# A change to a kernel

A Trainium2 kernel in Tile. Each change is traced through the code before it is run; then its result is given, and at the end why.

## The inputs

From the reference program:

~~~python
D_MODEL = 1024
BATCH = 1
SEQ = 2048
DEPTH = 1
GRID_W = 64
CTX_LEN = 256
N_MIXERS = 4
D_FF = 4 * D_MODEL
N_MOD = 6
EPS = 1e-6
CONV_W = 3
HG_HEAD_DIM = 128
HG_HEADS = D_MODEL // HG_HEAD_DIM
HG_CHUNK = 32
S5_GROUP = 16
S5_GROUPS = D_MODEL // S5_GROUP
S5_STATE = 64
S5_DT_MIN = 1e-3
S5_DT_MAX = 1e-1
NA_HEADS = 16
NA_HEAD_DIM = D_MODEL // NA_HEADS
NA_ROWS = 8
NA_COLS = 16
NA_STRIP = 2 * NA_COLS
kernel_name = 'hybrid_interleaved_dit_block'
_drawn_inputs = setup_inputs
def setup_inputs(seed: int = 0) -> dict:
    key = jax.random.key(seed)
    keys = iter(jax.random.split(key, 32))
    f32 = jnp.float32
    def normal(shape, std):
        return jax.random.normal(next(keys), shape, f32) * std
    n_a, n_b, n_c, n_d = (_layers_of(m) for m in range(N_MIXERS))
    d = D_MODEL
    lam_shape = (n_c, 2, S5_GROUPS, S5_STATE)
    return {
        'x': normal((BATCH, SEQ, d), 1.0),
        'c': normal((BATCH, d), 1.0),
        'ctx': normal((BATCH, CTX_LEN, d), 1.0),
        'c_ctx': normal((d,), 1.0),
        'ada_w': normal((DEPTH, d, N_MOD * d), 0.5 * d ** -0.5),
        'ada_b': normal((DEPTH, N_MOD * d), 0.02),
        'norm_gains': 1.0 + normal((DEPTH, 4, d), 0.02),
        'mlp_w_in': normal((DEPTH, d, D_FF), d ** -0.5),
        'mlp_w_out': normal((DEPTH, D_FF, d), D_FF ** -0.5),
        'sc_w_in': normal((n_a, d, 3 * d), d ** -0.5),
        'sc_conv': normal((n_a, CONV_W, d), CONV_W ** -0.5),
        'sc_w_out': normal((n_a, d, d), d ** -0.5),
        'hg_w_in': normal((n_b, d, 5 * d), d ** -0.5),
        'hg_lower_bound': normal((DEPTH, d), 0.1),
        'hg_norm': 1.0 + normal((n_b, d), 0.02),
        'hg_w_out': normal((n_b, d, d), d ** -0.5),
        's5_lam_re': -0.5 + normal(lam_shape, 0.01),
        's5_lam_im': math.pi * jnp.arange(S5_STATE, dtype=f32) + normal(lam_shape, 0.01),
        's5_log_dt': jax.random.uniform(next(keys), (n_c, 2, S5_GROUPS), f32,
                                        math.log(S5_DT_MIN), math.log(S5_DT_MAX)),
        's5_b_re': normal((n_c, S5_GROUPS, S5_STATE, S5_GROUP), (2 * S5_GROUP) ** -0.5),
        's5_b_im': normal((n_c, S5_GROUPS, S5_STATE, S5_GROUP), (2 * S5_GROUP) ** -0.5),
        's5_c_re': normal((n_c, 2, S5_GROUPS, S5_GROUP, S5_STATE), (2 * S5_STATE) ** -0.5),
        's5_c_im': normal((n_c, 2, S5_GROUPS, S5_GROUP, S5_STATE), (2 * S5_STATE) ** -0.5),
        's5_d': normal((n_c, d), 1.0),
        's5_w_glu': normal((n_c, d, 2 * d), d ** -0.5),
        'na_w_qkv': normal((n_d, d, 3 * d), d ** -0.5),
        'na_rpb': normal((n_d, NA_HEADS, 2 * NA_ROWS - 1, 2 * NA_COLS - 1), 0.1),
        'na_w_out': normal((n_d, d, d), d ** -0.5),
    }
def setup_inputs(seed=0):
    import zlib
    import numpy as np
    out = dict(_drawn_inputs(seed))
    spreads = {}
    factors = {'norm_gains': 3.828}
    for name, (base, spread) in spreads.items():
        noise = np.random.default_rng([zlib.crc32(name.encode()), seed]).standard_normal(out[name].shape)
        drawn = base * np.exp(spread * noise) if base else spread * noise
        out[name] = jnp.asarray(drawn.astype(out[name].dtype))
    for name, factor in factors.items():
        out[name] = (out[name] * factor).astype(out[name].dtype)
    return out
~~~

## The kernel

This version passes the check below.

~~~python
from contextlib import ExitStack
import numpy as _np
import concourse.bass as bass
import concourse.tile as tile
from concourse import mybir
from concourse._compat import with_exitstack
F32 = mybir.dt.float32
F32R = mybir.dt.float32r
AF = mybir.ActivationFunctionType
ALU = mybir.AluOpType
P = 128
D = 1024
SEQ = 2048
DFF = 4096
KT = D // P
TB = 512
NB = SEQ // TB
FC = 512
NCH = DFF // FC
FB = FC // P
EPS = 1e-6
@with_exitstack
def conv_block_kernel(ctx: ExitStack, tc: tile.TileContext, xt, c, cols, ada, w_first, w_sci, w_sco, w_in, w_out,
                      out):
    nc = tc.nc
    const = ctx.enter_context(tc.tile_pool(name="const", bufs=1))
    work = ctx.enter_context(tc.tile_pool(name="work", bufs=2))
    psum = ctx.enter_context(tc.tile_pool(name="psum", bufs=1, space=bass.MemoryType.PSUM))
    dram = ctx.enter_context(tc.tile_pool(name="dram", bufs=1, space=bass.MemoryType.DRAM))
    def sbuf(shape, dtype, tag, bufs, name):
        return work.tile(shape, dtype, tag=tag, bufs=bufs, name=name)
    def act_tile(name, dtype=F32R):
        return sbuf([P, TB], dtype, "act", 32, name)
    def tmp_tile(name, dtype=F32):
        return sbuf([P, TB], dtype, "tmp", 5, name)
    def stat_tile(name, dtype=F32):
        return sbuf([P, TB], dtype, "st", 5, name)
    def pair_tile(name):
        return sbuf([P, 2, TB], F32, "x", 4, name)
    def row_tile(name):
        return sbuf([P, TB], F32, "rb", 3, name)
    def y_pair(name):
        return sbuf([P, 2, TB], F32, "yt", KT, name)
    def y_tiles(name):
        pairs = [y_pair(f"{name}_{i}") for i in range(KT // 2)]
        return [t[:, s] for t in pairs for s in range(2)]
    def gh_tile(name, dtype=F32R):
        return sbuf([P, 2, TB], dtype, "gh", 8, name)
    def acc_bank(name):
        return psum.tile([P, TB], F32, tag="acc", bufs=6, name=name)
    def tp_bank(name):
        return psum.tile([P, TB], F32, tag="tp", bufs=2, name=name)
    def load_pair(src, name, tile=pair_tile):
        t = tile(name)
        nc.sync.dma_start(t, src)
        return t
    hbuf = [[dram.tile([P, 2, TB], F32, name=f"h{q}_{i}") for i in range(KT // 2)] for q in range(NB)]
    rbuf = [dram.tile([P, TB], F32, name=f"r{q}") for q in range(NB)]
    c_sb = sbuf([P, D], F32, "gh", 8, "c_sb")
    nc.sync.dma_start(c_sb, bass.AP(tensor=c.tensor, offset=c.offset, ap=[[0, P], [1, D]]))
    xt0 = [load_pair(xt[0, i], f"xt0_{i}") for i in range(KT // 2)]
    cols_sb = const.tile([P, 13, KT], F32, name="cols_sb")
    nc.sync.dma_start(cols_sb, cols)
    gain_sb, adab_sb, convw_sb = cols_sb[:, 0:4], cols_sb[:, 4:10], cols_sb[:, 10:13]
    onesf = const.tile([P, P], F32, name="onesf")
    nc.vector.memset(onesf, 1.0)
    zeros = tmp_tile("zeros")
    nc.vector.memset(zeros, 0.0)
    ones = const.tile([P, P], F32R, name="ones")
    nc.vector.tensor_copy(ones, onesf)
    silu = y_pair("silu").rearrange("p s n -> p (s n)")
    nc.scalar.activation(silu, c_sb, AF.Sigmoid)
    nc.vector.tensor_mul(silu, silu, c_sb)
    root_warm = const.tile([P, 1], F32, name="root_warm")
    nc.scalar.activation(root_warm, silu[:, 0:1], AF.Abs_reciprocal_sqrt)
    sb1 = const.tile([P, 2, KT], F32, name="sb1")
    nc.vector.tensor_scalar(sb1, adab_sb[:, 1:5:3, :], 1.0, None, op0=ALU.add)
    mods = const.tile([P, 6, KT], F32, name="mods")
    sh1, sc1, G2, sh2, sc2, G5 = (mods[:, m] for m in range(6))
    ucarry = const.tile([P, KT, 3], F32, name="ucarry")
    warm = acc_bank("warm")
    for i in range(5):
        nc.tensor.matmul(warm, onesf, zeros, start=True, stop=True)
    def split(dst_hi, dst_lo, src, eng=nc.vector):
        nc.scalar.copy(dst_hi, src)
        eng.tensor_sub(dst_lo, src, dst_hi.bitcast(F32))
    def load_weights(src, name, n=D, eng=nc.vector):
        raw = sbuf([P, D], F32, "wraw", 4, f"{name}_raw")
        nc.sync.dma_start(raw[:, :n], src)
        hi = sbuf([P, D], F32R, "whi", 3, f"{name}_hi")
        lo = sbuf([P, D], F32R, "wlo", 3, f"{name}_lo")
        split(hi[:, :n], lo[:, :n], raw[:, :n], eng)
        return hi, lo
    def terms(lhs, rhs):
        (lh, ll), (rh, rl) = lhs, rhs
        return (lh, rh), (lh, rl), (ll, rh)
    def mm3(ps, lhs, rhs, first, last):
        for i, (l, r) in enumerate(terms(lhs, rhs)):
            nc.tensor.matmul(ps, l, r, start=first and i == 0, stop=last and i == 2)
    def project(w, a, ps, ts=slice(0, TB)):
        for k in range(len(a)):
            s = slice(k * P, (k + 1) * P)
            mm3(ps, (w[0][:, s], w[1][:, s]), (a[k][0][:, ts], a[k][1][:, ts]), k == 0, k == len(a) - 1)
    class RootMean:
        def __init__(self, name, n=TB, apart=0, eng=nc.vector):
            self.name, self.n, self.acc, self.eps = name, n, None, EPS * D / P
            self.left, self.apart, self.eng = apart, None, eng
        def add(self, src):
            self.left -= 1
            sq = stat_tile(f"{self.name}_sq")[:, :self.n]
            nc.scalar.activation(sq, src, AF.Square)
            if self.left == 0:
                self.apart = sq
            elif self.acc is None:
                self.acc = sq
            elif self.eps:
                nc.vector.scalar_tensor_tensor(self.acc, sq, self.eps, self.acc, op0=ALU.add, op1=ALU.add)
                self.eps = 0
            else:
                self.eng.tensor_add(self.acc, self.acc, sq)
        def rows(self):
            name, n = self.name, self.n
            ps = tp_bank(f"{name}_ps")[:, :n]
            hi, lo = stat_tile(f"{name}_hi", F32R)[:, :n], stat_tile(f"{name}_lo", F32R)[:, :n]
            split(hi, lo, self.acc)
            nc.tensor.matmul(ps, ones, hi, start=True, stop=False)
            nc.tensor.matmul(ps, ones, lo, start=False, stop=True)
            return self.rows_of(ps)
        def sums(self):
            ps = tp_bank(f"{self.name}_ps")[:, :self.n]
            nc.tensor.matmul(ps, onesf, self.acc, start=True, stop=False)
            nc.tensor.matmul(ps, onesf, self.apart, start=False, stop=True)
            return ps
        def rows_of(self, ps):
            name, n = self.name, self.n
            v, c = stat_tile(f"{name}_v")[:, :n], stat_tile(f"{name}_c")[:, :n]
            nc.scalar.activation(c, ps, AF.Abs_reciprocal_sqrt, scale=1.0 / D)
            nc.vector.scalar_tensor_tensor(v, ps, -0.5 / D, c, op0=ALU.mult, op1=ALU.mult)
            nc.vector.tensor_mul(v, v, c)
            r = row_tile(f"{name}_r")[:, :n]
            self.last = nc.vector.scalar_tensor_tensor(r, v, 1.5, c, op0=ALU.add, op1=ALU.mult)
            return r
    def scaled(src, k, r, sc, name):
        v = tmp_tile(f"{name}_v")
        return v, nc.vector.scalar_tensor_tensor(v, src, sc[:, k:k + 1], r, op0=ALU.mult, op1=ALU.mult).ins
    def shifted(v, k, sh, name):
        hi, lo = act_tile(f"{name}_hi"), act_tile(f"{name}_lo")
        nc.scalar.activation(hi, v, AF.Identity, bias=sh[:, k:k + 1])
        nc.vector.scalar_tensor_tensor(lo, v, sh[:, k:k + 1], hi.bitcast(F32), op0=ALU.add, op1=ALU.subtract)
        return hi, lo
    def modulated(src, k, r, sc, sh, name):
        return shifted(scaled(src, k, r, sc, name)[0], k, sh, name)
    def mod_sum(m, j, t):
        nc.sync.dma_start(t, ada[m, j])
        nc.vector.scalar_tensor_tensor(t, t, 1.0, silu, op0=ALU.mult, op1=ALU.mult, accum_out=mods[:, m, j:j + 1])
    def mod_tile(j):
        for m in range(2):
            mod_sum(m, j, sbuf([P, D], F32, "gh", 8, f"ada{j}_{m}"))
        s = slice(j, j + 1)
        nc.vector.tensor_add(sh1[:, s], sh1[:, s], adab_sb[:, 0, s])
        nc.vector.scalar_tensor_tensor(sc1[:, s], sc1[:, s], sb1[:, 0, s], gain_sb[:, 0, s], op0=ALU.add, op1=ALU.mult)
    def mod_rest(m):
        for j in range(KT):
            mod_sum(m, j, sbuf([P, D], F32, "wraw", 4, f"adar{m}_{j}"))
            yield
        d = mods[:, m]
        if m == 3:
            nc.vector.tensor_add(d, d, adab_sb[:, 3])
        elif m == 4:
            nc.vector.tensor_add(d, d, sb1[:, 1])
            nc.vector.tensor_mul(d, d, gain_sb[:, 2])
        else:
            nc.vector.tensor_add(d, d, adab_sb[:, m])
            nc.vector.tensor_mul(d, d, gain_sb[:, 1 if m == 2 else 3])
        yield
    gated, parts = {}, {}
    def gate_split(q, j):
        gh, gl = act_tile(f"gh{q}_{j}"), act_tile(f"gl{q}_{j}")
        split(gh, gl, gated.pop((q, j)))
        parts[q, j] = gh, gl
    def gate(q, j, pc, pv, pb):
        cs = tmp_tile(f"cs{q}_{j}")
        nc.scalar.copy(cs, pc)
        n = TB + 3
        u = sbuf([P, n], F32, "cu", 2, f"u{q}_{j}")
        b = sbuf([P, n], F32, "cb", 2, f"b{q}_{j}")
        if q == 0:
            nc.vector.memset(u[:, 0:2], 0.0)
        else:
            nc.vector.tensor_copy(u[:, 0:2], ucarry[:, j, 0:2])
            nc.vector.tensor_copy(b[:, 0:1], ucarry[:, j, 2:3])
        nc.vector.tensor_mul(u[:, 2:2 + TB], cs, pv)
        nc.scalar.copy(b[:, 1:1 + TB], pb)
        lo, hi = (1 if q == 0 else 0), TB
        if q == NB - 1:
            nc.vector.memset(u[:, 2 + TB:3 + TB], 0.0)
            hi = TB + 1
        else:
            nc.vector.tensor_copy(ucarry[:, j, 0:2], u[:, TB:TB + 2])
            nc.vector.tensor_copy(ucarry[:, j, 2:3], b[:, TB:TB + 1])
        t = sbuf([P, n], F32, "ct", 1, f"t{q}_{j}")
        nc.vector.tensor_scalar(t[:, lo:hi], u[:, lo + 1:hi + 1], convw_sb[:, 1, j:j + 1], None, op0=ALU.mult)
        nc.vector.scalar_tensor_tensor(t[:, lo:hi], u[:, lo:hi], convw_sb[:, 0, j:j + 1], t[:, lo:hi],
                                       op0=ALU.mult, op1=ALU.add)
        nc.vector.scalar_tensor_tensor(t[:, lo:hi], u[:, lo + 2:hi + 2], convw_sb[:, 2, j:j + 1], t[:, lo:hi],
                                       op0=ALU.mult, op1=ALU.add)
        if q > 0:
            nc.vector.tensor_mul(gated[q - 1, j][:, TB - 1:TB], t[:, 0:1], b[:, 0:1])
            gate_split(q - 1, j)
        if j % 2 == 0:
            pair = gh_tile(f"g{q}_{j}", F32)
            gated[q, j], gated[q, j + 1] = pair[:, 0], pair[:, 1]
        g = gated[q, j]
        nc.vector.tensor_mul(g[:, 0:hi - 1], t[:, 1:hi], b[:, 1:hi])
    def conv_in(q, a, js=range(KT)):
        for j in js:
            ps = []
            for m in range(3):
                w = load_weights(w_sci[j, m], f"wc{q}_{j}_{m}")
                ps.append(acc_bank(f"c{q}_{j}_{m}"))
                project(w, a, ps[m])
            for _ in range(3):
                next(background, None)
            gate(q, j, *ps)
    def conv_out(q):
        g = [parts.pop((q, k)) for k in range(KT)]
        y, ssy = y_tiles(f"y{q}"), RootMean(f"ry{q}")
        for j in range(KT):
            w = load_weights(w_sco[j], f"wo{q}_{j}")
            ps = acc_bank(f"y{q}_{j}_ps")
            project(w, g, ps)
            nc.scalar.copy(y[j], ps)
            ssy.add(y[j])
        r = ssy.rows()
        ssh = RootMean(f"rh{q}")
        for i in range(KT // 2):
            xr = load_pair(xt[q, i], f"xr{q}_{i}")
            for s in range(2):
                j = 2 * i + s
                nc.vector.scalar_tensor_tensor(y[j], y[j], G2[:, j:j + 1], r, op0=ALU.mult, op1=ALU.mult)
                nc.vector.tensor_add(xr[:, s], y[j], xr[:, s])
                ssh.add(xr[:, s])
            nc.gpsimd.dma_start(hbuf[q][i], xr)
        nc.gpsimd.dma_start(rbuf[q], ssh.rows())
    def mlp_in(ch, a, between=None):
        hid = {q: [] for q in a}
        for f in range(FB):
            w = load_weights(w_in[ch * FB + f], f"wi{min(a)}_{ch}_{f}")
            for q in a:
                name = f"{q}_{ch}_{f}"
                ps = acc_bank(f"hid{name}")
                project(w, a[q], ps)
                r = tmp_tile(f"r{name}")
                nc.scalar.activation(r, ps, AF.Relu)
                s = tmp_tile(f"s{name}")
                nc.vector.tensor_mul(s, r, r)
                h = gh_tile(f"hh{name}")
                split(h[:, 0], h[:, 1], s)
                hid[q].append((h[:, 0], h[:, 1]))
            if f == 0 and between:
                between()
        return hid
    def accumulate(y, ps, ch, ss):
        if ch == 0:
            nc.scalar.copy(y, ps)
        else:
            nc.vector.tensor_add(y, ps, y)
        if ch == NCH - 1:
            ss.add(y)
    def mlp_out(ch, hid, y, ss):
        for i in range(KT // 2):
            w = load_weights(w_out[i, ch], f"wf{min(hid)}_{ch}_{i}")
            for s in range(2):
                j = 2 * i + s
                ws = [t[:, s * FC:(s + 1) * FC] for t in w]
                for q in hid:
                    ps = acc_bank(f"f{q}_{ch}_{j}")
                    project(ws, hid[q], ps)
                    accumulate(y[q][j], ps, ch, ss[q])
    def mlp_finish(q, y, r):
        for i in range(KT // 2):
            hr = load_pair(hbuf[q][i], f"hr{q}_{i}")
            for s in range(2):
                j = 2 * i + s
                nc.vector.scalar_tensor_tensor(y[j], y[j], G5[:, j:j + 1], r, op0=ALU.mult, op1=ALU.mult)
                nc.vector.tensor_add(hr[:, s], y[j], hr[:, s])
            nc.gpsimd.dma_start(out[q, i], hr)
    def finish_shared(q, y, h, r, ts, n):
        m = KT - n
        for j in range(m, KT):
            nc.scalar.activation(y[j][:, ts], y[j][:, ts], AF.Identity, scale=G5[:, j:j + 1])
        with tc.manual_schedule(engines={mybir.EngineType.DVE, mybir.EngineType.Pool}):
            for eng, part in ((nc.gpsimd, range(m, KT)), (nc.vector, range(m))):
                for i in range(part.start, part.stop, 2):
                    js = [j for j in (i, i + 1) if j in part]
                    for j in js:
                        if j >= m:
                            eng.tensor_mul(y[j][:, ts], y[j][:, ts], r)
                        else:
                            eng.scalar_tensor_tensor(y[j][:, ts], y[j][:, ts], G5[:, j:j + 1], r,
                                                     op0=ALU.mult, op1=ALU.mult)
                    for j in js:
                        eng.tensor_add(h[j][:, ts], y[j][:, ts], h[j][:, ts])
                    for j in js:
                        queue = nc.scalar if ts.start and j % 2 else nc.sync
                        queue.dma_start(out[q, j // 2][:, j % 2, ts], h[j][:, ts])
    def mlp_last(ch, a, y):
        q0, q1 = a
        hid = mlp_in(ch, {q0: a[q0]})[q0]
        w = []
        for i in range(KT // 2):
            raw = sbuf([P, D], F32, "wraw", 4, f"wl{i}_raw")
            nc.sync.dma_start(raw, w_out[i, ch])
            for s in range(2):
                hi, lo = act_tile(f"wl{i}_{s}_hi"), act_tile(f"wl{i}_{s}_lo")
                split(hi, lo, raw[:, s * FC:(s + 1) * FC])
                w.append((hi, lo))
        def out_of(q, hid, ss, ts, between=None):
            for j in range(KT):
                ps = acc_bank(f"f{q}_{ch}_{j}_{ts.start}")[:, ts]
                project(w[j], hid, ps, ts)
                accumulate(y[q][j][:, ts], ps, ch, ss)
                if j == 2 and between:
                    between()
        n = TB // 2
        ss = [RootMean(f"rf{q0}"), *(RootMean(f"rf{q1}_{i}", n, KT) for i in range(2))]
        rows = []
        out_of(q0, hid, ss[0], slice(0, TB))
        with tc.manual_schedule(engines={mybir.EngineType.PE}):
            hid = mlp_in(ch, {q1: a[q1]}, lambda: rows.append(ss[0].rows()))[q1]
        h = [load_pair(hbuf[q0][i], f"hr{q0}_{i}") for i in range(KT // 2)]
        finish_shared(q0, y[q0], [h[j // 2][:, j % 2] for j in range(KT)], rows[0], slice(0, TB), KT)
        h = [act_tile(f"hr{q1}_{j}", F32) for j in range(KT)]
        for j in range(KT):
            nc.sync.dma_start(h[j], hbuf[q1][j // 2][:, j % 2])
        out_of(q1, hid, ss[1], slice(0, n))
        with tc.manual_schedule(engines={mybir.EngineType.PE}):
            out_of(q1, hid, ss[2], slice(n, TB), lambda: rows.append(ss[1].rows_of(ss[1].sums())))
            rows.append(ss[2].rows_of(ss[2].sums()))
        finish_shared(q1, y[q1], h, rows[1], slice(0, n), 5)
        finish_shared(q1, y[q1], h, rows[2], slice(n, TB), 3)
    def x_rows(q):
        ss = RootMean(f"rx{q}")
        for i in range(KT // 2):
            t = load_pair(xt[q, i], f"xs{q}_{i}")
            for h in range(2):
                ss.add(t[:, h])
        return ss.rows()
    def a_of(q, r):
        res = []
        for i in range(KT // 2):
            t = load_pair(xt[q, i], f"xt{q}_{i}")
            for h in range(2):
                k = 2 * i + h
                res.append(modulated(t[:, h], k, r, sc1, sh1, f"a{q}_{k}"))
        return res
    def a2_of(q, tile=pair_tile):
        r = row_tile(f"r2_{q}")
        nc.sync.dma_start(r, rbuf[q])
        res = []
        for i in range(KT // 2):
            t = load_pair(hbuf[q][i], f"hm{q}_{i}", tile)
            for s in range(2):
                k = 2 * i + s
                res.append(modulated(t[:, s], k, r, sc2, sh2, f"m{q}_{k}"))
        return res
    background = (s for m in (2, 3, 4, 5) for s in mod_rest(m))
    ps, ss = tp_bank("rx0_ps"), RootMean("rx0")
    for i in range(KT // 2):
        sq = [stat_tile(f"rx0_{i}_{h}") for h in range(2)]
        nc.scalar.activation(sq[0], xt0[i][:, 0], AF.Square)
        if i < KT // 2 - 1:
            nc.scalar.activation(sq[1], xt0[i][:, 1], AF.Square)
        else:
            nc.vector.tensor_mul(sq[1], xt0[i][:, 1], xt0[i][:, 1])
        nc.vector.scalar_tensor_tensor(sq[0], sq[1], ss.eps * 2 / KT, sq[0], op0=ALU.add, op1=ALU.add)
        nc.tensor.matmul(ps, onesf, sq[0], start=i == 0, stop=i == KT // 2 - 1)
    r = ss.rows_of(ps)
    a, ps, first = [], [acc_bank(f"c0_{i}") for i in range(6)], None
    for k in range(KT):
        with tc.issue_after(first) if k else ExitStack():
            mod_tile(k)
        v, ins = scaled(xt0[k // 2][:, k % 2], k, r, sc1, f"a0_{k}")
        first = first or ins
        a.append(shifted(v, k, sh1, f"a0_{k}"))
        w = load_weights(w_first[k], f"w0_{k}", 6 * P, nc.gpsimd)
        for t in range(3):
            for i in range(6):
                s = slice(i * P, (i + 1) * P)
                l, m = terms((w[0][:, s], w[1][:, s]), a[k])[t]
                nc.tensor.matmul(ps[i], l, m, start=k == 0 and t == 0, stop=k == KT - 1 and t == 2)
    for j in range(2):
        gate(0, j, *ps[3 * j:3 * j + 3])
    conv_in(0, a, range(2, 5))
    r = x_rows(1)
    conv_in(0, a, range(5, 7))
    a1 = a_of(1, r)
    conv_in(0, a, range(7, 8))
    for q in range(1, NB):
        a = a1
        conv_in(q, a, range(4))
        if q < NB - 1:
            r = x_rows(q + 1)
        conv_in(q, a, range(4, 8))
        if q < NB - 1:
            a1 = a_of(q + 1, r)
        else:
            for j in range(KT):
                gate_split(q, j)
            a2 = {p: a2_of(p, lambda name: gh_tile(name, F32)) for p in range(2)}
        for _ in background:
            pass
        conv_out(q - 1)
    conv_out(NB - 1)
    for p in range(0, NB, 2):
        blocks = (p, p + 1)
        y = {q: y_tiles(f"f{q}") for q in blocks}
        ss = {q: RootMean(f"rf{q}") for q in blocks}
        for ch in range(NCH):
            if ch == NCH - 1 and p + 2 == NB:
                mlp_last(ch, a2, y)
                break
            if ch == 0:
                hid = {}
                for q in blocks:
                    hid.update(mlp_in(ch, {q: a2[q]}))
            else:
                hid = mlp_in(ch, a2)
            if ch == NCH - 1:
                a2 = {q: a2_of(q) for q in (p + 2, p + 3)}
            mlp_out(ch, hid, y, ss)
        if p + 2 < NB:
            for q in blocks:
                mlp_finish(q, y[q], ss[q].rows())
_INS = ["xt", "c", "cols", "ada", "w_first", "w_sci", "w_sco", "w_in", "w_out"]
def _layout(i):
    sci = i["sc_w_in"][0].reshape(KT, P, 3, KT, P)[:, :, [1, 2, 0]]
    return {
        "xt": i["x"][0].T.reshape(KT // 2, 2, P, NB, TB).transpose(3, 0, 2, 1, 4),
        "c": i["c"],
        "cols": _np.concatenate([i["norm_gains"][0], i["ada_b"][0].reshape(6, D), i["sc_conv"][0]])
                   .reshape(13, KT, P).transpose(2, 0, 1),
        "ada": i["ada_w"][0].T.reshape(6, KT, P, D),
        "w_first": sci[:, :, :, :2].transpose(0, 1, 3, 2, 4).reshape(KT, P, 6 * P),
        "w_sci": sci.transpose(3, 2, 1, 0, 4).reshape(KT, 3, P, D),
        "w_sco": i["sc_w_out"][0].reshape(KT, P, KT, P).transpose(2, 1, 0, 3).reshape(KT, P, D),
        "w_in": i["mlp_w_in"][0].reshape(KT, P, DFF // P, P).transpose(2, 1, 0, 3).reshape(DFF // P, P, D),
        "w_out": i["mlp_w_out"][0].reshape(NCH, FB, P, KT // 2, 2, P).transpose(3, 0, 2, 4, 1, 5)
                  .reshape(KT // 2, NCH, P, 2 * FC),
    }
def kernel(**inputs):
    import concourse.bacc as _bacc
    import concourse.tile as _tile
    from concourse.bass_utils import run_bass_kernel_spmd as _run
    nc = _bacc.Bacc("TRN2", target_bir_lowering=False, num_devices=1, dynamic_dma_scratch_size=1024)
    laid = _layout({k: _np.asarray(v) for k, v in inputs.items()
                    if k in ("x", "c", "ada_w", "ada_b", "norm_gains", "mlp_w_in", "mlp_w_out", "sc_w_in", "sc_conv",
                             "sc_w_out")})
    arrays, args = {}, []
    for name in _INS:
        a = _np.ascontiguousarray(laid[name])
        arrays[f"in_{name}_dram"] = a
        args.append(nc.dram_tensor(f"in_{name}_dram", a.shape, F32, kind="ExternalInput").ap())
    args.append(nc.dram_tensor("out_0_dram", (NB, KT // 2, P, 2, TB), F32, kind="ExternalOutput").ap())
    with _tile.TileContext(nc, schedule_with_timeline_sim=True) as tc:
        conv_block_kernel(tc, *args)
    r = _run(nc, [arrays], core_ids=[0])
    y = _np.asarray(r.results[0]["out_0_dram"])
    return y.transpose(0, 4, 1, 3, 2).reshape(1, SEQ, D)
~~~

## The check

Each version is built for the chip and then run in the instruction-level simulator with its race detector on. The run must end, and the outputs must be finite and agree with the reference within bounds. A version can fail by a data race, a semaphore race, a deadlock, NaN or inf, wrong values, a read of memory that it has not written, or a refusal by the build. The simulator fills memory that was never written with NaN and refuses most reads of bytes that still belong to an earlier tile. Tile gives a tile its slot at its first write; tiles of one tag take their slots in the order in which the code first writes them, while other ready work may be reordered; a deadlock over slots is found when the kernel is built.

## Change 1, to the kernel above

~~~diff
--- before.py
+++ after.py
@@ -15,10 +15,13 @@
 KT = D // P
 TB = 512
 NB = SEQ // TB
-FC = 512
-NCH = DFF // FC
-FB = FC // P
+KP = KT // 2
+NS = NB // 2
+NCH = DFF // D
 EPS = 1e-6
+PRODUCTS = (("a", "11", "11"), ("b", "S1", "T1"), ("a", "S2", "T2"), ("c", "12", "21"), ("a", "S3", "T3"),
+            ("b", "S4", "22"), ("a", "22", "T4"))
+TARGETS = ((0, 0, True), (1, 1, True), (0, 1, True), (0, 0, False), (1, 1, False), (0, 1, False), (1, 0, True))
 @with_exitstack
 def conv_block_kernel(ctx: ExitStack, tc: tile.TileContext, xt, c, cols, ada, w_first, w_sci, w_sco, w_in, w_out,
                       out):
@@ -27,38 +30,46 @@
     work = ctx.enter_context(tc.tile_pool(name="work", bufs=2))
     psum = ctx.enter_context(tc.tile_pool(name="psum", bufs=1, space=bass.MemoryType.PSUM))
     dram = ctx.enter_context(tc.tile_pool(name="dram", bufs=1, space=bass.MemoryType.DRAM))
-    def sbuf(shape, dtype, tag, bufs, name):
-        return work.tile(shape, dtype, tag=tag, bufs=bufs, name=name)
-    def act_tile(name, dtype=F32R):
-        return sbuf([P, TB], dtype, "act", 32, name)
-    def tmp_tile(name, dtype=F32):
-        return sbuf([P, TB], dtype, "tmp", 5, name)
-    def stat_tile(name, dtype=F32):
-        return sbuf([P, TB], dtype, "st", 5, name)
-    def pair_tile(name):
-        return sbuf([P, 2, TB], F32, "x", 4, name)
-    def row_tile(name):
-        return sbuf([P, TB], F32, "rb", 3, name)
-    def y_pair(name):
-        return sbuf([P, 2, TB], F32, "yt", KT, name)
+    bufs = {"ts": 41, "wf": 4, "wr": 7}
+    def sbuf(shape, dtype, tag, n, name):
+        return work.tile(shape, dtype, tag=tag, bufs=n, name=name)
+    def pair(name, tag="ts", dtype=F32):
+        return sbuf([P, 2, TB], dtype, tag, bufs[tag], name)
+    open_pairs = {}
+    def half(kind, name):
+        t = open_pairs.pop(kind, None)
+        if t is not None:
+            return t[:, 1]
+        t = open_pairs[kind] = pair(name)
+        return t[:, 0]
+    def tmp_tile(name):
+        return half("tmp", name)
+    def stat_tile(name):
+        return half("stat", name)
     def y_tiles(name):
-        pairs = [y_pair(f"{name}_{i}") for i in range(KT // 2)]
+        pairs = [pair(f"{name}_{i}") for i in range(KT // 2)]
         return [t[:, s] for t in pairs for s in range(2)]
-    def gh_tile(name, dtype=F32R):
-        return sbuf([P, 2, TB], dtype, "gh", 8, name)
+    def load(src, name, tag="ts"):
+        t = pair(name, tag)
+        nc.sync.dma_start(t, src)
+        return t
+    def dram_pair(name):
+        return dram.tile([P, 2, TB], F32, name=name)
+    def halves(src, name, tag):
+        hi, lo = pair(f"{name}_hi", tag, F32R), pair(f"{name}_lo", tag, F32R)
+        split(hi, lo, src)
+        return hi, lo
+    def flat(t):
+        return t.rearrange("p s n -> p (s n)")
     def acc_bank(name):
         return psum.tile([P, TB], F32, tag="acc", bufs=6, name=name)
     def tp_bank(name):
         return psum.tile([P, TB], F32, tag="tp", bufs=2, name=name)
-    def load_pair(src, name, tile=pair_tile):
-        t = tile(name)
-        nc.sync.dma_start(t, src)
-        return t
-    hbuf = [[dram.tile([P, 2, TB], F32, name=f"h{q}_{i}") for i in range(KT // 2)] for q in range(NB)]
-    rbuf = [dram.tile([P, TB], F32, name=f"r{q}") for q in range(NB)]
-    c_sb = sbuf([P, D], F32, "gh", 8, "c_sb")
+    h_buf = [[dram_pair(f"hb{s}_{k}") for k in range(KT)] for s in range(NS)]
+    r_buf = [dram_pair(f"rb{s}") for s in range(NS)]
+    c_sb = flat(pair("c_sb"))
     nc.sync.dma_start(c_sb, bass.AP(tensor=c.tensor, offset=c.offset, ap=[[0, P], [1, D]]))
-    xt0 = [load_pair(xt[0, i], f"xt0_{i}") for i in range(KT // 2)]
+    xt0 = [load(xt[0, i], f"xt0_{i}") for i in range(KT // 2)]
     cols_sb = const.tile([P, 13, KT], F32, name="cols_sb")
     nc.sync.dma_start(cols_sb, cols)
     gain_sb, adab_sb, convw_sb = cols_sb[:, 0:4], cols_sb[:, 4:10], cols_sb[:, 10:13]
@@ -68,7 +79,7 @@
     nc.vector.memset(zeros, 0.0)
     ones = const.tile([P, P], F32R, name="ones")
     nc.vector.tensor_copy(ones, onesf)
-    silu = y_pair("silu").rearrange("p s n -> p (s n)")
+    silu = flat(pair("silu"))
     nc.scalar.activation(silu, c_sb, AF.Sigmoid)
     nc.vector.tensor_mul(silu, silu, c_sb)
     root_warm = const.tile([P, 1], F32, name="root_warm")
@@ -85,10 +96,8 @@
         nc.scalar.copy(dst_hi, src)
         eng.tensor_sub(dst_lo, src, dst_hi.bitcast(F32))
     def load_weights(src, name, n=D, eng=nc.vector):
-        raw = sbuf([P, D], F32, "wraw", 4, f"{name}_raw")
+        raw, hi, lo = flat(pair(f"{name}_raw", "wf")), *(flat(pair(f"{name}_{x}", "wr", F32R)) for x in ("hi", "lo"))
         nc.sync.dma_start(raw[:, :n], src)
-        hi = sbuf([P, D], F32R, "whi", 3, f"{name}_hi")
-        lo = sbuf([P, D], F32R, "wlo", 3, f"{name}_lo")
         split(hi[:, :n], lo[:, :n], raw[:, :n], eng)
         return hi, lo
     def terms(lhs, rhs):
@@ -121,7 +130,8 @@
         def rows(self):
             name, n = self.name, self.n
             ps = tp_bank(f"{name}_ps")[:, :n]
-            hi, lo = stat_tile(f"{name}_hi", F32R)[:, :n], stat_tile(f"{name}_lo", F32R)[:, :n]
+            t = pair(f"{name}_parts", "ts", F32R)
+            hi, lo = t[:, 0], t[:, 1]
             split(hi, lo, self.acc)
             nc.tensor.matmul(ps, ones, hi, start=True, stop=False)
             nc.tensor.matmul(ps, ones, lo, start=False, stop=True)
@@ -137,14 +147,15 @@
             nc.scalar.activation(c, ps, AF.Abs_reciprocal_sqrt, scale=1.0 / D)
             nc.vector.scalar_tensor_tensor(v, ps, -0.5 / D, c, op0=ALU.mult, op1=ALU.mult)
             nc.vector.tensor_mul(v, v, c)
-            r = row_tile(f"{name}_r")[:, :n]
+            r = half("row", f"{name}_r")[:, :n]
             self.last = nc.vector.scalar_tensor_tensor(r, v, 1.5, c, op0=ALU.add, op1=ALU.mult)
             return r
     def scaled(src, k, r, sc, name):
         v = tmp_tile(f"{name}_v")
         return v, nc.vector.scalar_tensor_tensor(v, src, sc[:, k:k + 1], r, op0=ALU.mult, op1=ALU.mult).ins
     def shifted(v, k, sh, name):
-        hi, lo = act_tile(f"{name}_hi"), act_tile(f"{name}_lo")
+        t = pair(f"{name}_parts", "ts", F32R)
+        hi, lo = t[:, 0], t[:, 1]
         nc.scalar.activation(hi, v, AF.Identity, bias=sh[:, k:k + 1])
         nc.vector.scalar_tensor_tensor(lo, v, sh[:, k:k + 1], hi.bitcast(F32), op0=ALU.add, op1=ALU.subtract)
         return hi, lo
@@ -155,13 +166,13 @@
         nc.vector.scalar_tensor_tensor(t, t, 1.0, silu, op0=ALU.mult, op1=ALU.mult, accum_out=mods[:, m, j:j + 1])
     def mod_tile(j):
         for m in range(2):
-            mod_sum(m, j, sbuf([P, D], F32, "gh", 8, f"ada{j}_{m}"))
+            mod_sum(m, j, flat(pair(f"ada{j}_{m}")))
         s = slice(j, j + 1)
         nc.vector.tensor_add(sh1[:, s], sh1[:, s], adab_sb[:, 0, s])
         nc.vector.scalar_tensor_tensor(sc1[:, s], sc1[:, s], sb1[:, 0, s], gain_sb[:, 0, s], op0=ALU.add, op1=ALU.mult)
     def mod_rest(m):
         for j in range(KT):
-            mod_sum(m, j, sbuf([P, D], F32, "wraw", 4, f"adar{m}_{j}"))
+            mod_sum(m, j, flat(pair(f"adar{m}_{j}", "wf")))
             yield
         d = mods[:, m]
         if m == 3:
@@ -175,7 +186,8 @@
         yield
     gated, parts = {}, {}
     def gate_split(q, j):
-        gh, gl = act_tile(f"gh{q}_{j}"), act_tile(f"gl{q}_{j}")
+        t = pair(f"gs{q}_{j}", "ts", F32R)
+        gh, gl = t[:, 0], t[:, 1]
         split(gh, gl, gated.pop((q, j)))
         parts[q, j] = gh, gl
     def gate(q, j, pc, pv, pb):
@@ -208,8 +220,8 @@
             nc.vector.tensor_mul(gated[q - 1, j][:, TB - 1:TB], t[:, 0:1], b[:, 0:1])
             gate_split(q - 1, j)
         if j % 2 == 0:
-            pair = gh_tile(f"g{q}_{j}", F32)
-            gated[q, j], gated[q, j + 1] = pair[:, 0], pair[:, 1]
+            t2 = pair(f"g{q}_{j}")
+            gated[q, j], gated[q, j + 1] = t2[:, 0], t2[:, 1]
         g = gated[q, j]
         nc.vector.tensor_mul(g[:, 0:hi - 1], t[:, 1:hi], b[:, 1:hi])
     def conv_in(q, a, js=range(KT)):
@@ -234,135 +246,174 @@
         r = ssy.rows()
         ssh = RootMean(f"rh{q}")
         for i in range(KT // 2):
-            xr = load_pair(xt[q, i], f"xr{q}_{i}")
+            xr = load(xt[q, i], f"xr{q}_{i}")
             for s in range(2):
                 j = 2 * i + s
                 nc.vector.scalar_tensor_tensor(y[j], y[j], G2[:, j:j + 1], r, op0=ALU.mult, op1=ALU.mult)
                 nc.vector.tensor_add(xr[:, s], y[j], xr[:, s])
                 ssh.add(xr[:, s])
-            nc.gpsimd.dma_start(hbuf[q][i], xr)
-        nc.gpsimd.dma_start(rbuf[q], ssh.rows())
-    def mlp_in(ch, a, between=None):
-        hid = {q: [] for q in a}
-        for f in range(FB):
-            w = load_weights(w_in[ch * FB + f], f"wi{min(a)}_{ch}_{f}")
-            for q in a:
-                name = f"{q}_{ch}_{f}"
-                ps = acc_bank(f"hid{name}")
-                project(w, a[q], ps)
-                r = tmp_tile(f"r{name}")
-                nc.scalar.activation(r, ps, AF.Relu)
-                s = tmp_tile(f"s{name}")
-                nc.vector.tensor_mul(s, r, r)
-                h = gh_tile(f"hh{name}")
-                split(h[:, 0], h[:, 1], s)
-                hid[q].append((h[:, 0], h[:, 1]))
-            if f == 0 and between:
-                between()
-        return hid
-    def accumulate(y, ps, ch, ss):
-        if ch == 0:
-            nc.scalar.copy(y, ps)
-        else:
-            nc.vector.tensor_add(y, ps, y)
-        if ch == NCH - 1:
-            ss.add(y)
-    def mlp_out(ch, hid, y, ss):
-        for i in range(KT // 2):
-            w = load_weights(w_out[i, ch], f"wf{min(hid)}_{ch}_{i}")
-            for s in range(2):
-                j = 2 * i + s
-                ws = [t[:, s * FC:(s + 1) * FC] for t in w]
-                for q in hid:
-                    ps = acc_bank(f"f{q}_{ch}_{j}")
-                    project(ws, hid[q], ps)
-                    accumulate(y[q][j], ps, ch, ss[q])
-    def mlp_finish(q, y, r):
-        for i in range(KT // 2):
-            hr = load_pair(hbuf[q][i], f"hr{q}_{i}")
-            for s in range(2):
-                j = 2 * i + s
-                nc.vector.scalar_tensor_tensor(y[j], y[j], G5[:, j:j + 1], r, op0=ALU.mult, op1=ALU.mult)
-                nc.vector.tensor_add(hr[:, s], y[j], hr[:, s])
-            nc.gpsimd.dma_start(out[q, i], hr)
-    def finish_shared(q, y, h, r, ts, n):
-        m = KT - n
-        for j in range(m, KT):
-            nc.scalar.activation(y[j][:, ts], y[j][:, ts], AF.Identity, scale=G5[:, j:j + 1])
-        with tc.manual_schedule(engines={mybir.EngineType.DVE, mybir.EngineType.Pool}):
-            for eng, part in ((nc.gpsimd, range(m, KT)), (nc.vector, range(m))):
-                for i in range(part.start, part.stop, 2):
-                    js = [j for j in (i, i + 1) if j in part]
-                    for j in js:
-                        if j >= m:
-                            eng.tensor_mul(y[j][:, ts], y[j][:, ts], r)
-                        else:
-                            eng.scalar_tensor_tensor(y[j][:, ts], y[j][:, ts], G5[:, j:j + 1], r,
-                                                     op0=ALU.mult, op1=ALU.mult)
-                    for j in js:
-                        eng.tensor_add(h[j][:, ts], y[j][:, ts], h[j][:, ts])
-                    for j in js:
-                        queue = nc.scalar if ts.start and j % 2 else nc.sync
-                        queue.dma_start(out[q, j // 2][:, j % 2, ts], h[j][:, ts])
-    def mlp_last(ch, a, y):
-        q0, q1 = a
-        hid = mlp_in(ch, {q0: a[q0]})[q0]
+                nc.gpsimd.dma_start(h_buf[q // 2][j][:, q % 2], xr[:, s])
+        nc.gpsimd.dma_start(r_buf[q // 2][:, q % 2], ssh.rows())
+    def m_of(s):
+        r = load(r_buf[s], f"r2_{s}")
+        res = []
+        for k in range(KT):
+            v = load(h_buf[s][k], f"hm{s}_{k}")
+            hi, lo = pair(f"m{s}_{k}_hi", "ts", F32R), pair(f"m{s}_{k}_lo", "ts", F32R)
+            nc.vector.scalar_tensor_tensor(v, v, sc2[:, k:k + 1], r, op0=ALU.mult, op1=ALU.mult)
+            nc.scalar.activation(hi, v, AF.Identity, bias=sh2[:, k:k + 1])
+            nc.vector.scalar_tensor_tensor(lo, v, sh2[:, k:k + 1], hi.bitcast(F32), op0=ALU.add, op1=ALU.subtract)
+            res.append((hi, lo))
+        return res
+    h_store = [[[[dram_pair(f"hs{s}_{ch}_{kp}_{i}") for i in range(7)] for kp in range(KP)] for ch in range(NCH)]
+               for s in range(NS)]
+    def features(y, name, to):
+        y0, y2, y3 = y
+        y1 = pair(f"{name}_y1")
+        nc.vector.tensor_sub(y1[:, 0], y0[:, 1], y0[:, 0])
+        nc.vector.tensor_sub(y2[:, 1], y3[:, 0], y0[:, 1])
+        nc.vector.tensor_sub(y1[:, 1], y3[:, 0], y1[:, 0])
+        nc.vector.tensor_sub(y3[:, 1], y2[:, 0], y1[:, 1])
+        t = pair(f"{name}_11", "ts", F32R)
+        split(t[:, 0], t[:, 1], y0[:, 0])
+        tiles = [t]
+        for i, x in enumerate((y1, y2, y3)):
+            tiles += halves(x, f"{name}_{i}", "ts")
+        for i, t in enumerate(tiles):
+            nc.sync.dma_start(to[i], t.bitcast(F32))
+    def hidden(s, ch, kp, m):
+        name = f"{s}_{ch}_{kp}"
         w = []
-        for i in range(KT // 2):
-            raw = sbuf([P, D], F32, "wraw", 4, f"wl{i}_raw")
-            nc.sync.dma_start(raw, w_out[i, ch])
-            for s in range(2):
-                hi, lo = act_tile(f"wl{i}_{s}_hi"), act_tile(f"wl{i}_{s}_lo")
-                split(hi, lo, raw[:, s * FC:(s + 1) * FC])
-                w.append((hi, lo))
-        def out_of(q, hid, ss, ts, between=None):
-            for j in range(KT):
-                ps = acc_bank(f"f{q}_{ch}_{j}_{ts.start}")[:, ts]
-                project(w[j], hid, ps, ts)
-                accumulate(y[q][j][:, ts], ps, ch, ss)
-                if j == 2 and between:
-                    between()
-        n = TB // 2
-        ss = [RootMean(f"rf{q0}"), *(RootMean(f"rf{q1}_{i}", n, KT) for i in range(2))]
-        rows = []
-        out_of(q0, hid, ss[0], slice(0, TB))
-        with tc.manual_schedule(engines={mybir.EngineType.PE}):
-            hid = mlp_in(ch, {q1: a[q1]}, lambda: rows.append(ss[0].rows()))[q1]
-        h = [load_pair(hbuf[q0][i], f"hr{q0}_{i}") for i in range(KT // 2)]
-        finish_shared(q0, y[q0], [h[j // 2][:, j % 2] for j in range(KT)], rows[0], slice(0, TB), KT)
-        h = [act_tile(f"hr{q1}_{j}", F32) for j in range(KT)]
-        for j in range(KT):
-            nc.sync.dma_start(h[j], hbuf[q1][j // 2][:, j % 2])
-        out_of(q1, hid, ss[1], slice(0, n))
-        with tc.manual_schedule(engines={mybir.EngineType.PE}):
-            out_of(q1, hid, ss[2], slice(n, TB), lambda: rows.append(ss[1].rows_of(ss[1].sums())))
-            rows.append(ss[2].rows_of(ss[2].sums()))
-        finish_shared(q1, y[q1], h, rows[1], slice(0, n), 5)
-        finish_shared(q1, y[q1], h, rows[2], slice(n, TB), 3)
+        for h in range(2):
+            raw = load(w_in[ch, kp, :, 2 * h:2 * h + 2], f"wi{name}_{h}", "wf")
+            w.append(halves(raw, f"wi{name}_{h}", "wr"))
+        e = [pair(f"e{name}_{i}") for i in range(3)]
+        for i in range(2):
+            for q in range(2):
+                ps = acc_bank(f"hid{name}_{i}_{q}")
+                for k in range(KT):
+                    cs = slice(k % KP * P, (k % KP + 1) * P)
+                    mm3(ps, tuple(t[:, i, cs] for t in w[k // KP]), tuple(t[:, q] for t in m[k]), k == 0, k == KT - 1)
+                nc.scalar.activation(e[0][:, q] if i == 0 else e[1 + q][:, 0], ps, AF.Relu)
+        for t in (e[0], e[1][:, 0], e[2][:, 0]):
+            nc.scalar.activation(t, t, AF.Square)
+        features(e, f"h{name}", h_store[s][ch][kp])
+    def one(res, name, t):
+        res[name] = t[:, 0], t[:, 1]
+    def two(res, names, tiles):
+        for i, n in enumerate(names):
+            res[n] = tuple(t[:, i] for t in tiles)
+    def load_hidden(s, ch):
+        tiles = [[None] * 7 for _ in range(KP)]
+        for group in ((0,), (1, 2), (3, 4), (5, 6)):
+            for kp in range(KP):
+                for i in group:
+                    t = tiles[kp][i] = pair(f"h{kp}_{i}", "ts", F32R)
+                    nc.gpsimd.dma_start(t, h_store[s][ch][kp][i].bitcast(F32R))
+        sets = []
+        for x in tiles:
+            res = {}
+            one(res, "11", x[0])
+            for i, names in enumerate((("T1", "T2"), ("21", "T3"), ("22", "T4"))):
+                two(res, names, x[1 + 2 * i:3 + 2 * i])
+            sets.append(res)
+        return sets
+    def lone(src, name, tag):
+        t = pair(name, tag, F32R)
+        split(t[:, 0], t[:, 1], src)
+        return t
+    WEIGHTS = ("11",), ("S1", "S2"), ("12", "22"), ("S3", "S4")
+    def weights(src, name, res):
+        x0, xa = (pair(f"{name}_x{i}", "wf") for i in range(2))
+        nc.sync.dma_start(x0, src[:, 0:2])
+        nc.sync.dma_start(xa, src[:, 2:4])
+        yield
+        tiles = [lone(x0[:, 0], f"{name}_11", "wr")]
+        one(res, "11", tiles[0])
+        yield
+        xs = pair(f"{name}_xs", "wf")
+        nc.vector.tensor_add(xs[:, 0], x0[:, 1], xa[:, 1])
+        nc.vector.tensor_sub(xs[:, 1], xs[:, 0], x0[:, 0])
+        tiles += halves(xs, f"{name}_s12", "wr")
+        two(res, WEIGHTS[1], tiles[1:3])
+        yield
+        nc.vector.tensor_sub(xs[:, 0], x0[:, 0], x0[:, 1])
+        nc.vector.tensor_sub(xs[:, 1], xa[:, 0], xs[:, 1])
+        tiles += halves(xa, f"{name}_a2", "wr")
+        two(res, WEIGHTS[2], tiles[3:5])
+        yield
+        tiles += halves(xs, f"{name}_s34", "wr")
+        two(res, WEIGHTS[3], tiles[5:7])
+        yield
+    def product(a, b, e, name, add, between):
+        banks = {}
+        for m, ((bank, an, bn), (i, j, first)) in enumerate(zip(PRODUCTS, TARGETS)):
+            new = bank not in banks
+            if new:
+                banks[bank] = psum.tile([P, TB], F32, tag="acc", bufs=6, name=f"{name}_{bank}")
+            ps = banks[bank]
+            for kp in range(KP):
+                cs = slice(kp * P, (kp + 1) * P)
+                (lh, ll), (rh, rl) = a[an], b[kp][bn]
+                for n, (l, r) in enumerate(((lh, rh), (lh, rl), (ll, rh))):
+                    nc.tensor.matmul(ps, l[:, cs], r, start=new and kp == 0 and n == 0,
+                                     stop=kp == KP - 1 and n == 2, skip_group_check=True)
+            dst = e[1 + j][:, 0] if i and len(e) == 3 else e[i][:, j]
+            with tc.high_priority():
+                if first and not add:
+                    nc.scalar.copy(dst, ps)
+                else:
+                    nc.vector.tensor_add(dst, ps, dst)
+            between(m)
+    class PairRootMean:
+        def __init__(self, name):
+            self.name, self.acc, self.eps = name, None, EPS * D / P
+        def add(self, x):
+            sq = pair(f"{self.name}_sq")
+            nc.scalar.activation(sq, x, AF.Square)
+            if self.acc is None:
+                self.acc = sq
+            elif self.eps:
+                nc.vector.scalar_tensor_tensor(self.acc, sq, self.eps, self.acc, op0=ALU.add, op1=ALU.add)
+                self.eps = 0
+            else:
+                nc.vector.tensor_add(self.acc, self.acc, sq)
+        def rows(self):
+            r, v = pair(f"{self.name}_r"), pair(f"{self.name}_v")
+            hi, lo = halves(self.acc, self.name, "ts")
+            for i in range(2):
+                ps = tp_bank(f"{self.name}_ps{i}")
+                nc.tensor.matmul(ps, ones, hi[:, i], start=True, stop=False)
+                nc.tensor.matmul(ps, ones, lo[:, i], start=False, stop=True)
+                nc.scalar.activation(r[:, i], ps, AF.Abs_reciprocal_sqrt, scale=1.0 / D)
+                nc.vector.scalar_tensor_tensor(v[:, i], ps, -0.5 / D, r[:, i], op0=ALU.mult, op1=ALU.mult)
+                nc.vector.tensor_mul(v[:, i], v[:, i], r[:, i])
+                nc.vector.scalar_tensor_tensor(r[:, i], v[:, i], 1.5, r[:, i], op0=ALU.add, op1=ALU.mult)
+            return r
+    f_buf = [dram_pair(f"fb{k}") for k in range(KT)]
+    def finish(s, f, ss):
+        r = ss.rows()
+        for k in range(KT):
+            h = load(h_buf[s][k], f"hr{s}_{k}")
+            t = f[k] if s else load(f_buf[k], f"fr{k}")
+            nc.vector.scalar_tensor_tensor(t, t, G5[:, k:k + 1], r, op0=ALU.mult, op1=ALU.mult)
+            nc.vector.tensor_add(h, t, h)
+            nc.sync.dma_start(out[s, k], h)
+            yield
     def x_rows(q):
         ss = RootMean(f"rx{q}")
         for i in range(KT // 2):
-            t = load_pair(xt[q, i], f"xs{q}_{i}")
+            t = load(xt[q, i], f"xs{q}_{i}")
             for h in range(2):
                 ss.add(t[:, h])
         return ss.rows()
     def a_of(q, r):
         res = []
         for i in range(KT // 2):
-            t = load_pair(xt[q, i], f"xt{q}_{i}")
+            t = load(xt[q, i], f"xt{q}_{i}")
             for h in range(2):
                 k = 2 * i + h
                 res.append(modulated(t[:, h], k, r, sc1, sh1, f"a{q}_{k}"))
-        return res
-    def a2_of(q, tile=pair_tile):
-        r = row_tile(f"r2_{q}")
-        nc.sync.dma_start(r, rbuf[q])
-        res = []
-        for i in range(KT // 2):
-            t = load_pair(hbuf[q][i], f"hm{q}_{i}", tile)
-            for s in range(2):
-                k = 2 * i + s
-                res.append(modulated(t[:, s], k, r, sc2, sh2, f"m{q}_{k}"))
         return res
     background = (s for m in (2, 3, 4, 5) for s in mod_rest(m))
     ps, ss = tp_bank("rx0_ps"), RootMean("rx0")
@@ -407,31 +458,55 @@
         else:
             for j in range(KT):
                 gate_split(q, j)
-            a2 = {p: a2_of(p, lambda name: gh_tile(name, F32)) for p in range(2)}
+            m = m_of(0)
         for _ in background:
             pass
         conv_out(q - 1)
     conv_out(NB - 1)
-    for p in range(0, NB, 2):
-        blocks = (p, p + 1)
-        y = {q: y_tiles(f"f{q}") for q in blocks}
-        ss = {q: RootMean(f"rf{q}") for q in blocks}
+    def run_makers(makers, i):
+        def between(m):
+            if m in (1, 3, 5, 6):
+                next(makers[i + 1], None)
+            if m == 5:
+                next(makers[i + 2], None)
+        return between
+    rest = iter(())
+    for s in range(NS):
         for ch in range(NCH):
-            if ch == NCH - 1 and p + 2 == NB:
-                mlp_last(ch, a2, y)
-                break
-            if ch == 0:
-                hid = {}
-                for q in blocks:
-                    hid.update(mlp_in(ch, {q: a2[q]}))
-            else:
-                hid = mlp_in(ch, a2)
+            for kp in range(KP):
+                if s and (ch, kp) == (0, 2):
+                    rest = finish(0, f, ss)
+                hidden(s, ch, kp, m)
+                if (ch, kp) > (1, 0):
+                    next(rest, None)
+        for _ in rest:
+            pass
+        units = [(ch, jp) for ch in range(NCH) for jp in range(KP)]
+        ws = [{} for _ in units]
+        makers = [weights(w_out[jp, ch], f"wf{s}_{ch}_{jp}", w) for (ch, jp), w in zip(units, ws)] + [iter(())] * 2
+        for _ in range(5):
+            next(makers[0])
+        next(makers[1])
+        h = load_hidden(s, 0)
+        f, ss = [pair(f"f{s}_{j}") for j in range(KT)], PairRootMean(f"rf{s}")
+        for i, (ch, jp) in enumerate(units):
+            js = jp, jp + KP
+            e = [f[j] for j in js]
+            product(ws[i], h, e, f"f{s}_{ch}_{jp}", ch > 0, run_makers(makers, i))
             if ch == NCH - 1:
-                a2 = {q: a2_of(q) for q in (p + 2, p + 3)}
-            mlp_out(ch, hid, y, ss)
-        if p + 2 < NB:
-            for q in blocks:
-                mlp_finish(q, y[q], ss[q].rows())
+                for j in js:
+                    ss.add(f[j])
+                    if s == 0:
+                        nc.sync.dma_start(f_buf[j], f[j])
+            if jp == KP - 2:
+                if ch < NCH - 1:
+                    h_next = load_hidden(s, ch + 1)
+                elif s < NS - 1:
+                    m = m_of(s + 1)
+            if jp == KP - 1:
+                h = h_next
+    for _ in finish(NS - 1, f, ss):
+        pass
 _INS = ["xt", "c", "cols", "ada", "w_first", "w_sci", "w_sco", "w_in", "w_out"]
 def _layout(i):
     sci = i["sc_w_in"][0].reshape(KT, P, 3, KT, P)[:, :, [1, 2, 0]]
@@ -444,9 +519,10 @@
         "w_first": sci[:, :, :, :2].transpose(0, 1, 3, 2, 4).reshape(KT, P, 6 * P),
         "w_sci": sci.transpose(3, 2, 1, 0, 4).reshape(KT, 3, P, D),
         "w_sco": i["sc_w_out"][0].reshape(KT, P, KT, P).transpose(2, 1, 0, 3).reshape(KT, P, D),
-        "w_in": i["mlp_w_in"][0].reshape(KT, P, DFF // P, P).transpose(2, 1, 0, 3).reshape(DFF // P, P, D),
-        "w_out": i["mlp_w_out"][0].reshape(NCH, FB, P, KT // 2, 2, P).transpose(3, 0, 2, 4, 1, 5)
-                  .reshape(KT // 2, NCH, P, 2 * FC),
+        "w_in": i["mlp_w_in"][0].reshape(2, KP, P, NCH, 2, KP, P).transpose(3, 5, 2, 0, 4, 1, 6)
+                 .reshape(NCH, KP, P, 4, TB),
+        "w_out": i["mlp_w_out"][0].reshape(NCH, 2, KP, P, 2, KP, P).transpose(5, 0, 3, 1, 4, 2, 6)
+                  .reshape(KP, NCH, P, 4, TB),
     }
 def kernel(**inputs):
     import concourse.bacc as _bacc
@@ -461,9 +537,9 @@
         a = _np.ascontiguousarray(laid[name])
         arrays[f"in_{name}_dram"] = a
         args.append(nc.dram_tensor(f"in_{name}_dram", a.shape, F32, kind="ExternalInput").ap())
-    args.append(nc.dram_tensor("out_0_dram", (NB, KT // 2, P, 2, TB), F32, kind="ExternalOutput").ap())
+    args.append(nc.dram_tensor("out_0_dram", (NS, KT, P, 2, TB), F32, kind="ExternalOutput").ap())
     with _tile.TileContext(nc, schedule_with_timeline_sim=True) as tc:
         conv_block_kernel(tc, *args)
     r = _run(nc, [arrays], core_ids=[0])
     y = _np.asarray(r.results[0]["out_0_dram"])
-    return y.transpose(0, 4, 1, 3, 2).reshape(1, SEQ, D)
+    return y.transpose(0, 3, 4, 1, 2).reshape(1, SEQ, D)
~~~

### Trace

1. Hunks in order.
- Constants: `KP`=4, `NS`=2, `NCH`=4, tables `PRODUCTS`, `TARGETS`.
- Tags merged into `ts` (41), `wf` (4), `wr` (7), all [P,2,512] 4-byte tiles; `half` hands out halves of a `ts` pair; `h_buf`, `r_buf` per block pair; `c_sb`, `xt0`, `silu` in `ts`.
- `load_weights`: raw in `wf`, hi/lo in `wr`.
- `rows`, `rows_of`, `shifted`, `mod_tile`, `gate_split`, `gate`: tiles in `ts`; `mod_rest` in `wf`.
- `conv_out` stores into `h_buf[q // 2][j][:, q % 2]`, `r_buf`.
- New MLP: `m_of`, `features`, `hidden`, `load_hidden`, `weights`, `product` (banks a, b, c of `acc`), `PairRootMean`, `finish`; DRAM `h_store`, `f_buf`.
- `x_rows`, `a_of` use `load`; `a2_of` removed; `m = m_of(0)` at q=3.
- Main loop over s, ch, kp and 16 units; new layouts of `w_in`, `w_out`, `out`.

2. Does SBUF hold it? 52 slots × 4096 = 212,992 B. `cu`, `cb`, `ct`: 5 × 2,080 = 10,400. Constants: 416+512+512+32+64+192+96 = 1,824. Total 225,216. The Trainium skill, "SBUF — State Buffer", gives 224 KiB = 229,376 per partition; less the 1,024 of `dynamic_dma_scratch_size` leaves 228,352. It fits by about 3,000 B.

3. Layouts. `w_out` becomes (jp, ch, p, h, o, kp, p'), so `x0[:, 0]`=A11, `x0[:, 1]`=A21, `xa[:, 0]`=A12, `xa[:, 1]`=A22. Output half o with jp is feature tile o·4+jp, matching `js = jp, jp + KP`. `w_in` becomes (ch, kp, p, dh, i, dk, p'); `w[k // KP]` picks dh, `cs` picks dk, and the hidden index ch·1024+i·512+kp·128 agrees with `w_out`. `y.transpose(0, 3, 4, 1, 2)` gives token s·1024+half·512+t, feature k·128+p, as `h_buf` was written.

4. Is the algebra right? S1=A21+A22, S2=S1−A11, S3=A11−A21, S4=A12−S2. `features`: T1=B12−B11, T3=B22−B12, T2=B22−T1, `y3[:, 1]`=B21−T2, the negative of Winograd's T4.
- m0: a=A11·B11, copied to C11. m3 adds A12·B21.
- m1: b=S1·T1, copied to C22. m4: a=A11B11+S2T2+S3T3 added to C22.
- m2: a=A11B11+S2T2, copied to C12. m5: b=S1T1+S4·B22 added to C12.
- m6: a plus A22·(B21−T2), copied to C21.
All four quadrants match Winograd's form.

5. Bank a is read after m0 and accumulated at m2 with `start=new and ...` false. The Trainium skill, "PSUM — Partial Sum Buffer", states that the last-matmul flag has no effect on the written bits and that a synchronised read of a partial sum is allowed. Each of a, b, c is its own bank. The cost is a dependency: m2's matmuls must follow `nc.scalar.copy(dst, ps)` of m0, and m5's must follow the copy of m1. Step 10 uses this.

6. DMA operands. `nc.sync.dma_start(to[i], t.bitcast(F32))` is F32 to F32. `load_hidden` writes F32R tiles; the Trainium skill, "DMA: Bandwidth & Descriptors", says a float32r destination always casts and that casting belongs to GpSimd, which is the queue used. All 16 `hidden` calls write `h_store[s]` before `load_hidden(s, 0)`. `m_of(0)` reads blocks 0 and 1, stored by `conv_out(0)`, `conv_out(1)` at q=1, 2. `finish(0, ...)` reads `f_buf`, written at ch=3 of s=0.

7. `wr` and `wf` in the units. A unit holds 7 `wr` tiles. `between` makes the next "11" at m=1 (old "11" free after m0), S1/S2 at m=3 (free after m2), 12/22 at m=5 (S3/S4 free after m5), S3/S4 at m=6 (12/22 free after m6). One load step plus four steps fill `ws[i+1]` before use. `wf` at m=5 holds `xs` and two new loads, 3 of 4. Each request is covered by a release.

8. `ts` in the convolution. The heaviest point is q=3: `parts[2]` 8, `parts[3]` 8, `m` 16 = 32; `conv_out(2)` adds `y` 4, the `acc` pair and a rotating `sq` pair, 38. `parts[2]` leaves before `rows` and `xr`. In `hidden`: `m` 16, `e` 3, `y1`, `t`, six halves = 27, plus at most seven for `finish`. Both stay under 41.

9. `ts` in the units, s=0, ch=0. `h = load_hidden(s, 0)` takes 4×7 = 28 slots. `f = [pair(...)]` takes none yet, since a slot comes at the first write.
- Unit jp=0 first writes `f[0]` (m0), `f[4]` (m1): 30.
- jp=1: `f[1]`, `f[5]`: 32.
- jp=2: `f[2]`, `f[6]`: 34.
- `if jp == KP - 2:` then runs `h_next = load_hidden(s, ch + 1)`: 28 first writes of tag `ts`.
- jp=3 then first writes `f[3]` (m0) and `f[7]` (m1).
In the code the first writes of `f[3]` and `f[7]` come after all 28 of `h_next`, and tiles of one tag are first written in code order. Can 28 slots come free without `f[3]`?

10. 41 − 34 = 7 slots are free. The old `h` leaves only when unit jp=3 has read it.
- The four "11" tiles are read by m0 alone, which needs no `f`: 4 released, 11 in all.
- T1/T2 tiles (8) are last read at m2, on bank a, behind the copy of a into `f[3][:, 0]`.
- 21/T3 tiles (8) are last read at m4, also bank a.
- 22/T4 tiles (8) are read at m5 and m6, behind the copies into `f[7]` and `f[3]`.
- The six `f` tiles live to ch=3.
Reordering m1 and m3 forward frees nothing, because each shares its tiles with a blocked product. So 11 tiles of `h_next` get slots; the 12th waits on a release that needs m2; m2 waits on the copy into `f[3]`; that copy waits behind `h_next` tiles 12 to 28. The cycle is closed on every schedule.

11. Remaining trips. For ch=1, 2 all eight `f` hold slots (36), unit jp=3 needs no new `ts` tile, and `h_next` fills as `h` drains. At ch=3 the `f` tiles of s=0 leave after `dma_start(f_buf[j], f[j])`; `m_of(1)` precedes the last `sq` tiles but waits only on `h`, which jp=3 releases unaided. `rest` is advanced 11 times for 8 yields. s=1, ch=0 repeats the pattern of step 10. The removed `manual_schedule` blocks carried order only for code that is also removed. The definitions of `skip_group_check` and `tc.high_priority` are not printed.

12. Weighing. Space, layouts, algebra, DMA engines and the `wr`/`wf` rotation close. The one fault found is the `ts` cycle at s=0, ch=0 between `load_hidden(s, 1)` and the first write of `f[3]`: 28 slots wanted, 11 obtainable. It depends on no timing and arises before any value is computed. The forecast is a deadlock over slots, found when the kernel is built.

Verdict before the run: it deadlocks (chance of passing: 10 in 100).

### Result

The version deadlocked.

~~~text
DeadlockException: Deadlock detected!
Tile wf0_1_1_x1_8856 (needed by I-8858, InstDMACopy from kernel.py::329) is waiting for a slot of tag 'wf' of pool 'work' (bufs=4); all of that tag's slots are held by wf0_1_0_x0_8681, wf0_1_0_x1_8682, wf0_1_0_xs_8816, wf0_1_1_x0_8855.
Tile h3_2_8724 (needed by I-8725, InstDMACopy from kernel.py::312) is waiting for a slot of tag 'ts' of pool 'work' (bufs=41); all of that tag's slots are held by f0_0_8340, f0_1_8341, f0_2_8342, f0_4_8344, f0_5_8345, f0_6_8346, h0_0_8702, h0_1_8292, h0_1_8710, h0_2_8294, h0_2_8712, h0_3_8308, h0_4_8310, h0_5_8324, h0_6_8326, h1_0_8704, h1_1_8296, h1_1_8714, h1_2_8298, h1_2_8716, h1_3_8312, h1_4_8314, h1_5_8328, h1_6_8330, h2_0_8706, h2_1_8300, h2_1_8718, h2_2_8302, h2_2_8720, h2_3_8316, h2_4_8318, h2_5_8332, h2_6_8334, h3_0_8708, h3_1_8304, h3_1_8722, h3_2_8306, h3_3_8320, h3_4_8322, h3_5_833 [cut]
Tile wf0_1_0_s12_lo_8820 (needed by I-8822, InstTensorTensor from kernel.py::97) is waiting for a slot of tag 'wr' of pool 'work' (bufs=7); all of that tag's slots are held by wf0_0_3_a2_hi_8677, wf0_0_3_a2_lo_8678, wf0_0_3_s12_hi_8645, wf0_0_3_s12_lo_8646, wf0_0_3_s34_hi_8698, wf0_0_3_s34_lo_8699, wf0_1_0_s12_hi_8819.
If the tiles on a line above must be live at the same time, raise bufs= for their tag or give some of them another tag.
  line 541, in kernel: with _tile.TileContext(nc, schedule_with_timeline_sim=True) as tc:
~~~

## Trying a fix

Step 10 found this fault: `h3_2_8724` is the 12th `h_next` tile, and the holders of `ts` include f0_0 to f0_2 and f0_4 to f0_6, not f0_3 or f0_7. The fix moves the load behind unit jp=3 in code order. The `wf` and `wr` lines are consequences.

~~~diff
--- before.py
+++ after.py
@@ -499,11 +499,8 @@
                     if s == 0:
                         nc.sync.dma_start(f_buf[j], f[j])
-            if jp == KP - 2:
-                if ch < NCH - 1:
-                    h_next = load_hidden(s, ch + 1)
-                elif s < NS - 1:
-                    m = m_of(s + 1)
-            if jp == KP - 1:
-                h = h_next
+            if ch == NCH - 1 and jp == KP - 2 and s < NS - 1:
+                m = m_of(s + 1)
+            if ch < NCH - 1 and jp == KP - 1:
+                h = load_hidden(s, ch + 1)
     for _ in finish(NS - 1, f, ss):
         pass
~~~

At ch=0 all eight `f` tiles now get slots before the next load: 28 + 8 = 36 of 41. The next 28 tiles take 5 free slots and then those that unit jp=3 releases unaided, in both values of `s`. `m_of(1)` keeps its place, where every `f` tile is already written. What remains is a fault hidden behind the deadlock: `finish` interleaved with `hidden`, rounding of the seven-product form, or a race. The counts favour a pass. Chance of passing: 82 in 100.

The patched version passed the check.

The pass confirms that writing `f[3]` and `f[7]` before the next load clears the cycle, and that the `wf` and `wr` waits went with it; the patched version was not run on a chip. It cures the fault. It gives up issuing `h_next` one unit ahead in code order, at ch=1 and 2 too, where step 11 found no cycle. The same line serves s=1, ch=0; no run tested the move separately for each `ch` or `s`.

## Why change 1 failed

The rule comes from the check: tiles of one tag are first written in code order, so a prefetch that cannot get all its slots without a certain release may not stand before the first write of a tile of its tag on which that release depends.

Before the change `y_pair` had its own tag `yt` with `KT` slots, apart from `gh` and `act`. The merge into `ts` put the accumulators and the prefetched operands in one order.

On a chip. The build stops while the instructions are being ordered, so no program exists and nothing reaches a chip.

The trace in hindsight. Steps 9 and 10 decided the case, and both hold: 34 slots held, 7 free, 4 released by m0, the twelfth load blocked. Step 11's remark that s=1, ch=0 repeats the pattern holds by the same count.

Step 2 took 2,080 bytes for a 515-element tile without a printed source for the padding. The patched version keeps the same tags and `bufs`, so its pass settles that the space suffices. For the simulator it also settles the layouts, the algebra and the unprinted `skip_group_check` and `tc.high_priority`. The `wr` and `wf` waits do not refute step 7: the pass came with that rotation unchanged.

To carry over. When several tags are merged into one and a prefetch is issued ahead of a tile's first write, count the slots obtainable at that point. Check that every release the prefetch needs is independent of tiles of the same tag first written later in the code.
